# A change to a kernel

A Trainium2 kernel in Tile. Each change is traced through the code before it is run; then its result is given, and at the end why.

## The inputs

From the reference program:

~~~python
D_MODEL = 1024
BATCH = 1
SEQ = 256
DEPTH = 2
GRID_W = 64
CTX_LEN = 256
EPS = 1e-6
ROPE_BASE = 10000.0
SSM_HEADS = 16
SSM_HEAD_DIM = 64
SSM_INNER = SSM_HEADS * SSM_HEAD_DIM
SSM_GROUPS = 2
SSM_STATE = 128
SSM_CONV = 5
SSM_CHUNK = 128
SSM_CONV_DIM = SSM_INNER + 2 * SSM_GROUPS * SSM_STATE
SWA_Q_HEADS = 8
SWA_KV_HEADS = 2
SWA_HEAD_DIM = 128
SWA_WINDOW = 128
SWA_BLOCK = 128
MLA_HEADS = 8
MLA_Q_RANK = 384
MLA_KV_RANK = 256
MLA_NOPE = 128
MLA_ROPE = 64
MLA_QK = MLA_NOPE + MLA_ROPE
MLA_V = 128
MLA_Q_BLOCK = 128
N_BRANCH = 3
FFN_HIDDEN = -(-8 * D_MODEL // (3 * 256)) * 256
IN_WIDTHS = (
    SSM_CONV_DIM,
    2 * SSM_HEADS,
    SWA_KV_HEADS * SWA_HEAD_DIM,
    SWA_KV_HEADS * SWA_HEAD_DIM,
    MLA_KV_RANK,
    MLA_ROPE,
    SSM_INNER,
    SWA_Q_HEADS * SWA_HEAD_DIM,
    MLA_Q_RANK,
    N_BRANCH * D_MODEL,
)
N_KV_SPLITS = 6
KV_COLS = sum(IN_WIDTHS[:N_KV_SPLITS])
IN_COLS = sum(IN_WIDTHS)
kernel_name = 'hybrid_ssd_swa_mla_dit_block'
~~~

The reference program's inputs, by name, type and shape:

~~~text
x: float32 [1, 256, 1024]
c: float32 [1, 1024]
ctx: float32 [1, 256, 1024]
c_ctx: float32 [1024]
w_mod: float32 [2, 1024, 6144]
b_mod: float32 [2, 6144]
norm1_g: float32 [2, 1024]
norm2_g: float32 [2, 1024]
w_in: float32 [2, 1024, 7904]
ssm_conv_w: float32 [2, 5, 1536]
ssm_conv_b: float32 [2, 1536]
ssm_dt_bias: float32 [2, 2, 16]
ssm_a_log: float32 [2, 2, 16]
ssm_d: float32 [2, 16]
ssm_norm_g: float32 [2, 1024]
swa_q_norm_g: float32 [2, 128]
swa_k_norm_g: float32 [2, 128]
swa_sink: float32 [2, 8]
mla_q_lat_g: float32 [2, 384]
mla_kv_lat_g: float32 [2, 256]
w_mla_uq: float32 [2, 384, 1536]
w_mla_ukv: float32 [2, 256, 2048]
mla_q_norm_g: float32 [2, 192]
mla_k_norm_g: float32 [2, 192]
w_p_ssm: float32 [2, 1024, 1024]
w_p_swa: float32 [2, 1024, 1024]
w_p_mla: float32 [2, 1024, 1024]
w_out: float32 [2, 1024, 1024]
w_ffn_in: float32 [2, 1024, 5632]
w_ffn_out: float32 [2, 2816, 1024]
~~~

## The kernel

This version passes the check below. Parts that the changes do not touch are left out, as marked.

~~~python
import math
from contextlib import ExitStack
from itertools import chain
import numpy as np
import concourse.bass as bass
import concourse.tile as tile
from concourse import mybir
F32 = mybir.dt.float32
F32R = mybir.dt.float32r
BF16 = mybir.dt.bfloat16
AF = mybir.ActivationFunctionType
ALU = mybir.AluOpType
AX = mybir.AxisListType
PSUM = bass.MemoryType.PSUM
DRAM = bass.MemoryType.DRAM
P = 128
D = 1024
KT = 8
SEQ = 256
CTX = 256
DEPTH = 2
EPS = 1e-6
HID = 2816
HT = HID // P
NH = 8
NSSM = 16
NEG = -1.0e30
SWA_SCALE = 128 ** -0.5
MLA_SCALE = 192 ** -0.5
WB = 1024
NU = 74
NRAW = 4
NHI = 3
AHEAD = 200
LAG = 1
R = (2, 4, 6)
F_MOD = (1.5, 0.1)
F_SSM = (6.0, 6.0)
F_SWA = (((5, 0), (4, 1.3)), ((5, 0), (4, 1.3)))
F_MLA = (((1.5, 2.6), (1.5, 2.6), (1.5, 2.6), (4.6, 0)), ((1.5, 2.6), (1.5, 2.6), (1.5, 2.6), (4.6, 0)))
def weave(main, *fills):
    acc = [0.0] * len(fills)
    for x in main:
        for i, fill in enumerate(fills):
            acc[i] += x[i] if isinstance(x, tuple) else x or 0
            while acc[i] > 0:
                c = next(fill, 1e9) or 0.3
                acc[i] -= abs(c)
                if c < 0:
                    break
def drain(gen):
    for _ in gen:
        pass
class Kern:
    def __init__(self, tc, nc, d, es):
        self.tc, self.nc, self.d, self.es = tc, nc, d, es
        self.n = 0
        self.c = es.enter_context(tc.tile_pool(name="const", bufs=1))
        self.lp = es.enter_context(tc.tile_pool(name="layer", bufs=1))
        self.sm = es.enter_context(tc.tile_pool(name="small", bufs=3))
        self.w = es.enter_context(tc.tile_pool(name="wts", bufs=2))
        self.u = es.enter_context(tc.tile_pool(name="units", bufs=NU))
        self.pp = es.enter_context(tc.tile_pool(name="psum", bufs=4, space=PSUM))
        self.dr = es.enter_context(tc.tile_pool(name="scr", bufs=1, space=DRAM))
    def nm(self, s):
        self.n += 1
        return f"{s}_{self.n}"
    def U(self, dt=F32, name="u"):
        return self.u.tile([P, 512], dt, tag="u", name=self.nm(name))
    def HL(self, name, n=512):
        if n == 512:
            return self.U(F32R, name + "h"), self.U(F32R, name + "l")
        t = self.U(F32R, name)
        return t[:, 0:256], t[:, 256:512]
    def S(self, shape, tag, dt=F32, bufs=None):
        return self.sm.tile(list(shape), dt, tag=tag, name=self.nm(tag), bufs=bufs)
    def PS(self, tag):
        return self.pp.tile([P, 512], F32, tag=tag, name=self.nm(tag), bufs={"mm": 4, "s": 2, "t": 2}[tag])
    def wraw(self, src, n):
        raw = self.w.tile([P, WB], F32, tag="raw", name=self.nm("raw"), bufs=NRAW)
        self.nc.sync.dma_start(raw[:, :n], src)
        return raw
    def wsplit(self, src, n):
        nc = self.nc
        raw = self.wraw(src, n)
        hi = self.w.tile([P, WB], F32R, tag="hi", name=self.nm("hi"), bufs=NHI)
        lo = self.w.tile([P, WB], F32R, tag="lo", name=self.nm("lo"), bufs=NHI)
        with self.tc.high_priority(AHEAD):
            nc.scalar.activation(hi[:, :n], raw[:, :n], AF.Copy)
            nc.vector.tensor_tensor(lo[:, :n], raw[:, :n], hi[:, :n].bitcast(F32), ALU.subtract)
        return hi, lo
    def mm3(self, out, a, b, start, stop):
        mm = self.nc.tensor.matmul
        mm(out, a[0], b[0], start=start, stop=False)
        mm(out, a[0], b[1], start=False, stop=False)
        mm(out, a[1], b[0], start=False, stop=stop)
    def hilo(self, hi, lo, src, scale=None):
        nc = self.nc
        if scale is None:
            nc.scalar.activation(hi, src, AF.Copy)
            nc.vector.tensor_tensor(lo, src, hi.bitcast(F32), ALU.subtract)
        else:
            nc.scalar.activation(hi, src, AF.Identity, scale=scale)
            nc.vector.scalar_tensor_tensor(lo, src, scale, hi.bitcast(F32), ALU.mult, ALU.subtract)
    def rsqrt(self, out, v):
        self.nc.gpsimd.tensor_tensor(out, v, self.mhalf[:, 0 : v.free_size()], ALU.pow)
    def setup(self):
        nc, d, c = self.nc, self.d, self.c
        def load(name, shape, pool=None, dt=F32, src=None):
            t = (pool or c).tile(list(shape), dt, name="c_" + name)
            nc.scalar.dma_start(t, d[name] if src is None else src)
            return t
        self.cT = load("cT", [P, KT, 2])
        self.crowd = [self.U(name="crow") for _ in range(2)]
        for j in range(2):
            nc.scalar.dma_start(self.crowd[j][0:2, :], d["crow"][:, j * 512 : j * 512 + 512])
        self.ident = load("ident", [P, P])
        self.ones = c.tile([P, P], F32, name="ones")
        nc.gpsimd.memset(self.ones, 1.0)
        self.mhalf = c.tile([P, 32], F32, name="mhalf")
        nc.gpsimd.memset(self.mhalf, -0.5)
        th = self.S([P, KT, 2], "cth")
        self.cs = c.tile([P, KT, 2], F32, name="cs")
        nc.scalar.activation(th, self.cT, AF.Tanh, scale=0.5)
        nc.vector.scalar_tensor_tensor(self.cs, th, 1.0, self.cT, ALU.add, ALU.mult)
        nc.vector.tensor_scalar(self.cs, self.cs, 0.5, None, ALU.mult)
        for t in self.crowd:
            th = self.U(name="cth")
            nc.scalar.activation(th[0:2, :], t[0:2, :], AF.Tanh, scale=0.5)
            nc.vector.scalar_tensor_tensor(t[0:2, :], th[0:2, :], 1.0, t[0:2, :], ALU.add, ALU.mult)
            nc.vector.tensor_scalar(t[0:2, :], t[0:2, :], 0.5, None, ALU.mult)
        self.mod = [c.tile([P, 48, 2], F32, name=f"mod{l}") for l in range(DEPTH)]
        self.gm = [[c.tile([P, KT, 2], F32, name=f"gm{l}{i}") for i in range(2)] for l in range(DEPTH)]
        x = self.load_x()
        self.bmod = load("b_mod", [P, DEPTH, 48])
        self.g1 = load("g1", [P, DEPTH, KT])
        self.g2 = load("g2", [P, DEPTH, KT])
        self.triu = load("triu", [P, P])
        self.tril = load("tril", [P, P])
        self.params(0)
        return x
    def masks(self):
        nc, c = self.nc, self.c
        self.identb = c.tile([P, P], BF16, name="identb")
        nc.vector.tensor_copy(self.identb, self.ident)
        self.maskb = c.tile([P, 2, P], BF16, name="maskb")
        nc.vector.tensor_scalar(self.maskb[:, 0, :], self.tril, -NEG, NEG, ALU.mult, ALU.add)
        nc.vector.tensor_scalar(self.maskb[:, 1, :], self.triu, -NEG, NEG, ALU.mult, ALU.add)
    def mod_pe(self, l, ch):
        nc = self.nc
        ps = [self.PS("mm")[0:2, :] for _ in range(2)]
        for k in range(KT):
            raw = self.wraw(self.d["w_mod"][l, ch, k], 1024)
            for j in range(2):
                nc.tensor.matmul(ps[j], self.cs[:, k, :], raw[:, j * 512 : j * 512 + 512], start=(k == 0), stop=(k == KT - 1))
            if k < KT - 1:
                yield
        tp = self.PS("t")
        for j in range(2):
            row = self.U(name="modr")[0:2, :]
            nc.scalar.activation(row, ps[j], AF.Copy)
            for m in range(4):
                o = 2 * (4 * j + m)
                nc.tensor.transpose(tp[:, o : o + 2], row[:, m * P : (m + 1) * P], self.ident[0:2, 0:2])
        o = self.mod[l][:, ch * 8 : ch * 8 + 8, :]
        nc.vector.tensor_copy(o, tp[:, 0:16].rearrange("p (m s) -> p m s", s=2))
        self.mod_end(l, ch)
        yield
    def mod_rows(self):
        nc = self.nc
        sel = self.c.tile([P, 2, P], F32, name="sel")
        self.crow = []
        for s in range(2):
            nc.vector.tensor_copy(sel[0:2, s, :], self.ident[0:2, s : s + 1].to_broadcast([2, P]))
            for j in range(2):
                ps = self.PS("s")
                nc.tensor.matmul(ps, sel[0:2, s, :], self.crowd[j][0:2, :], start=True, stop=True)
                t = self.U(name="crow")
                nc.scalar.activation(t, ps, AF.Copy)
                self.crow.append(t)
    def mod_dve(self, l, ch):
        nc = self.nc
        for m in range(8):
            raw = [self.U(name="mraw") for _ in range(2)]
            for j in range(2):
                nc.sync.dma_start(raw[j], self.d["w_modT"][l, ch, m][:, j * 512 : j * 512 + 512])
            for s in range(2):
                o = self.mod[l][:, ch * 8 + m, s : s + 1]
                for j in range(2):
                    junk = self.S([P, 512], "junk", dt=BF16, bufs=1)
                    nc.vector.tensor_tensor_reduce(junk, raw[j], self.crow[2 * s + j], 1.0,
                                                   o if j else 0.0, ALU.mult, ALU.add, o)
                if m == 7 and s == 1:
                    self.mod_end(l, ch)
                yield 1.0
    def mod_end(self, l, ch):
        nc = self.nc
        o = self.mod[l][:, ch * 8 : ch * 8 + 8, :]
        b = self.bmod[:, l, ch * 8 : ch * 8 + 8].unsqueeze(2).to_broadcast([P, 8, 2])
        nc.vector.tensor_tensor(o, o, b, ALU.add)
        if ch in (1, 4):
            g = (self.g1 if ch == 1 else self.g2)[:, l, :].unsqueeze(2).to_broadcast([P, KT, 2])
            gm = self.gm[l][0 if ch == 1 else 1]
            nc.vector.tensor_scalar(gm, o, 1.0, None, ALU.add)
            nc.vector.tensor_tensor(gm, gm, g, ALU.mult)
        elif ch in (2, 5):
            nc.vector.tensor_scalar(o, o, 0.5, None, ALU.mult)
    def norm(self, l, which, streams, x, accs, hs, rest=None):
        nc = self.nc
        gm = self.gm[l][which]
        sh = self.mod[l][:, which * 24 : which * 24 + 8, :]
        bcs, late = {}, []
        def stats(s):
            acc = accs[s]
            st = self.PS("t")
            for j in range(2):
                nc.tensor.matmul(st[:, j : j + 1], acc[:, j * P : (j + 1) * P], self.ones[:, 0:1], start=True, stop=True)
            v = self.S([P, 2], "nv")
            nc.vector.tensor_scalar(v, st[:, 0:2], 1.0 / D, EPS, ALU.mult, ALU.add)
            bcs[s] = self.S([P, 2], "nrs")
            self.rsqrt(bcs[s], v)
        def factor(s):
            dg = self.U(name="ndg")[:, 0:256]
            for j in range(2):
                nc.vector.tensor_scalar(dg[:, j * P : (j + 1) * P], self.ident, bcs[s][:, j : j + 1], None, ALU.mult)
            bcs[s] = self.PS("t")
            nc.tensor.matmul(bcs[s][:, 0:256], self.ones, dg, start=True, stop=True)
        def part(k, s):
            if k == len(hs):
                hs.append((self.U(F32R, "hh"), self.U(F32R, "hl")))
            c = slice(s * 256, s * 256 + 256)
            t = self.U(name="nt")[:, 0:256]
            nc.vector.scalar_tensor_tensor(t, x(k, s), gm[:, k, s : s + 1], bcs[s][:, 0:256], ALU.mult, ALU.mult)
            hi, lo = hs[k][0][:, c], hs[k][1][:, c]
            nc.scalar.activation(hi, t, AF.Identity, bias=sh[:, k, s : s + 1])
            late.append((lo, t, sh[:, k, s : s + 1], hi, (k, s)))
        if rest is None:
            for s in streams:
                stats(s)
            for s in streams:
                factor(s)
            todo = [(k, s) for k in range(KT) for s in streams]
        else:
            rest[0]()
            stats(0)
            rest[1]()
            factor(0)
            todo = [(k, s) for s in streams for k in range(KT)]
        for i, ks in enumerate(todo):
            part(*ks)
            if rest and i == R[0]:
                rest[2]()
            if rest and i == R[1]:
                stats(1)
            if rest and i == R[2]:
                factor(1)
            if len(late) > 1:
                yield self.norm_lo(*late.pop(0))
        yield self.norm_lo(*late.pop(0))
    def norm_lo(self, lo, t, sh, hi, ks):
        self.nc.vector.scalar_tensor_tensor(lo, t, sh, hi.bitcast(F32), ALU.add, ALU.subtract)
        return ks
    def sq_acc(self, accs, k, s, ap):
        nc = self.nc
        if k == 0:
            if s == 0:
                self.acc = self.U(name="acc")
            accs[s] = self.acc[:, s * 256 : s * 256 + 256]
            nc.scalar.activation(accs[s], ap, AF.Square)
        else:
            sq = self.U(name="nsq")[:, 0:256]
            nc.scalar.activation(sq, ap, AF.Square)
            nc.vector.tensor_tensor(accs[s], accs[s], sq, ALU.add)
    def lin_a(self, src, act, cols):
        ps = self.PS("mm")
        n = cols.stop - cols.start
        hi, lo = self.wsplit(src, 1024)
        for k in range(KT):
            w = slice(k * P, (k + 1) * P)
            self.mm3(ps[:, :n], (hi[:, w], lo[:, w]), (act[k][0][:, cols], act[k][1][:, cols]), k == 0, k == KT - 1)
        return ps[:, :n]
    def lin_as(self, srcs, act, cols):
        n = cols.stop - cols.start
        ws = [self.wsplit(src, 1024) for src in srcs]
        pss = [self.PS("mm")[:, :n] for _ in srcs]
        for k in range(KT):
            w = slice(k * P, (k + 1) * P)
            for ps, (hi, lo) in zip(pss, ws):
                self.mm3(ps, (hi[:, w], lo[:, w]), (act[k][0][:, cols], act[k][1][:, cols]), k == 0, k == KT - 1)
        return pss
    def lin_an(self, srcs, act, norm):
        ws = [self.wsplit(src, 1024) for src in srcs]
        pss = []
        for k, s in norm:
            if not pss:
                pss = [self.PS("mm") for _ in srcs]
            w, c = slice(k * P, (k + 1) * P), slice(s * 256, s * 256 + 256)
            for ps, (hi, lo) in zip(pss, ws):
                self.mm3(ps[:, c], (hi[:, w], lo[:, w]), (act[k][0][:, c], act[k][1][:, c]), k == 0, k == KT - 1)
        return pss
    def lin_b(self, blocks, act, n, tts, whole=False):
        pss = {tt: self.PS("mm") for tt in tts}
        k0, tot = 0, sum(b[1] for b in blocks)
        for src, nk in blocks:
            hi, lo = self.wsplit(src, nk * n)
            for tt in tts:
                for k in range(nk):
                    a = act[k0 + k]
                    c = slice(tt * P, (tt + 1) * P)
                    w = slice(k * n, (k + 1) * n)
                    self.mm3(pss[tt][:, :n], (a[0][:, c], a[1][:, c]), (hi[:, w], lo[:, w]),
                             k0 + k == 0, k0 + k == tot - 1)
            k0 += nk
            if not whole:
                yield len(tts) * nk * 3 * n / 2400
        return pss
    def lin_bn(self, blocks, act, n, norm):
        ws = [(*self.wsplit(src, nk * n), nk) for src, nk in blocks[:-1]]
        pss = []
        def mm(w, i, k, s):
            for tt in (2 * s, 2 * s + 1):
                c = slice(tt * P, (tt + 1) * P)
                w_ = slice(i * n, (i + 1) * n)
                self.mm3(pss[tt][:, :n], (act[k][0][:, c], act[k][1][:, c]), (w[0][:, w_], w[1][:, w_]), k == 0, k == KT - 1)
        k1 = KT - blocks[-1][1]
        for k, s in norm:
            if not pss:
                pss = [self.PS("mm") for _ in range(4)]
# ... lines 329 to 334 left out
            if k == 3 or k == 7:
                yield 0
        w = self.wsplit(blocks[-1][0], blocks[-1][1] * n)
        for s in (0, 1):
            for k in range(k1, KT):
                mm(w, k - k1, k, s)
        return pss
    def lin_t(self, ws, act, n, tt):
        ps = self.PS("mm")
        k0, tot = 0, sum(w[1] for w in ws)
        c = slice(tt * P, (tt + 1) * P)
        for (hi, lo), nk in ws:
            for k in range(nk):
                w = slice(k * n, (k + 1) * n)
                self.mm3(ps[:, :n], (act[k0][0][:, c], act[k0][1][:, c]), (hi[:, w], lo[:, w]), k0 == 0, k0 == tot - 1)
                k0 += 1
        return ps
    def params(self, l):
        nc, d, lp = self.nc, self.d, self.lp
        def load(name, shape):
            t = lp.tile(list(shape), F32, tag="p_" + name, name=self.nm("p_" + name))
            nc.scalar.dma_start(t, d[name][l])
            return t
# ... lines 358 to 363 left out
        a = lp.tile([P, 32], F32, tag="p_a", name=self.nm("a"))
# ... lines 365 to 367 left out
        ns = lp.tile([P, 8], F32, tag="p_ns", name=self.nm("ns"))
# ... lines 369 to 371 left out
    def tables(self, l):
# ... lines 373 to 380 left out
        for i in range(2):
            g = gr[:, 2 * P + i * 64 : 2 * P + (i + 1) * 64]
            gk = lp.tile([P, 64], F32, tag=f"p_gk{i}", name=self.nm("gk"))
            nc.vector.tensor_copy(gk, g)
            p["gkr"].append(gk)
            for key, src, w, g in (("rs", ropes, P, gr[:, i * P : (i + 1) * P]), ("rm", ropem, 64, g)):
                t = lp.tile([P, 2, 2, w], F32, tag=f"p_{key}{i}", name=self.nm(key))
                nc.vector.tensor_tensor(t[:, 0], src[:, 0], g.unsqueeze(1).to_broadcast([P, 2, w]), ALU.mult)
                v = lambda ap: ap.rearrange("p (a b f) -> p a b f", a=2, b=2)
                for b in range(2):
                    for tt in range(2):
                        nc.vector.tensor_tensor(v(t[:, 1, tt])[:, :, b], v(src[:, 1, tt])[:, :, b],
                                                v(g)[:, :, 1 - b], ALU.mult)
                p[key].append(t)
# ... lines 395 to 409 left out
    def attend(self, heads, n):
        nc = self.nc
        def blocks():
            for qts, sink, vt, scale, ys, split, fill in heads:
                hd = len(ys)
                ys.append(None)
                y = self.HL("y", n) if split else self.U(name="y")
                groups = {}
                for i, (score, kts, col) in enumerate(qts):
                    last = i == len(qts) - 1
                    end = last or qts[i + 1][2] // 2 != col // 2
                    fin = (lambda hd=hd, ys=ys, y=y: ys.__setitem__(hd, y)) if last else None
                    yield score, kts, col, sink, vt, y, groups, end, split, fin, scale, fill
# ... lines 423 to 425 left out
        while True:
            lag.append(cur)
            old, cur, new = lag.pop(0), new, next(it, None)
            if not (old or cur or new or pv or any(lag)):
                return
            if old:
                pt, kts = old[0], old[1][1]
                tp = self.PS("t")
                for i in range(len(kts)):
                    nc.tensor.transpose(tp[:, i * P : (i + 1) * P], pt[:, i * P : (i + 1) * P], self.ident)
            if new:
                score, kts, sink, scale, fill = new[0], new[1], new[3], new[10], new[11]
# ... lines 438 to 449 left out
            if old:
                _, kts, col, _, vt, y, groups, end, split, fin, *_ = old[1]
                g = col // 2
                if g not in groups:
                    groups[g] = [(self.U(F32R, "pth"), self.U(F32R, "ptl")) for _ in range(len(kts) // 2)]
                for j, (ph, pl) in enumerate(groups[g]):
                    o = lambda x: x.rearrange("p (k q) -> p k q", k=2)[:, :, (col % 2) * P : (col % 2) * P + P]
                    self.hilo(o(ph), o(pl), tp[:, j * 256 : j * 256 + 256].rearrange("p (k q) -> p k q", k=2))
                if end:
                    pv.append((groups.pop(g), kts, g, vt, y, split, fin))
# ... lines 460 to 476 left out
    def attend_pv(self, pts, kts, g, vt, y, split, fin):
        O = self.PS("mm")
        for i, k in enumerate(kts):
            c = slice((i % 2) * 256, (i % 2) * 256 + 256)
            self.mm3(O[:, 0:256], vt(k), (pts[i // 2][0][:, c], pts[i // 2][1][:, c]), i == 0, i == len(kts) - 1)
        c = slice(g * 256, g * 256 + 256)
        if split:
            self.hilo(y[0][:, c], y[1][:, c], O[:, 0:256])
        else:
            self.nc.scalar.activation(y[:, c], O[:, 0:256], AF.Copy)
        if fin:
            fin()
    def ssm_inproj(self, l, h, norm):
# ... lines 490 to 499 left out
        blocks = [(d["w_ckd"][l, i], 2) for i in range(4)]
        if norm is None:
            pss = yield from self.lin_b(blocks, h, 352, tts)
        else:
            pss = yield from self.lin_bn(blocks, h, 352, norm)
        for tt in tts:
            ps = pss[tt]
# ... lines 507 to 543 left out
        ps = self.PS("t")
        f3 = lambda ap: ap.rearrange("p (t h) -> p t h", t=4)
        nc.tensor.matmul(f3(ps[:, 0:64]), self.triu, da[:, :, 0, :], start=True, stop=True)
        nc.tensor.matmul(f3(ps[:, 64:128]), self.tril, da[:, :, 1, :], start=True, stop=True)
        nc.tensor.matmul(ps[:, 128:256], self.ones, da.rearrange("p t d h -> p (t d h)"), start=True, stop=True)
        fg = self.fg = d4(0, 2)
        for i in range(2):
# ... lines 551 to 564 left out
        ps = self.PS("t")
        nc.tensor.transpose(ps[:, 0:P], fg.rearrange("p t d h -> p (t d h)"), self.ident)
        nc.vector.tensor_copy(fgT, ps[:, 0:P])
        scr = self.scr = self.dr.tile([P, P], F32, tag="scr", name=self.nm("scr"))
# ... lines 569 to 576 left out
        def first(m):
            n = cols(m).stop
            ps = self.lin_a(self.d["w_xbc"][l, m], h, cols(m))
            x, v = xv[m] = self.U(name="cx"), self.U(name="cv")
            def out():
                nc.scalar.activation(x[:, :n], ps, AF.Copy)
                nc.scalar.activation(v[:, :n], ps, AF.Identity, scale=w[:, m, 2:3], bias=p["convb"][:, m : m + 1])
            return out
        def second(m):
            n = cols(m).stop
            x, v = xv[m]
            r3 = lambda t: t[:, :n].rearrange("p (s t) -> p s t", s=n // 256)
            for j in (0, 1, 3, 4):
                i, o = slice(max(0, j - 2), 256 + min(0, j - 2)), slice(max(0, 2 - j), 256 + min(0, 2 - j))
                nc.vector.scalar_tensor_tensor(r3(v)[:, :, o], r3(x)[:, :, i], w[:, m, j : j + 1], r3(v)[:, :, o], ALU.mult, ALU.add)
            t = th[m] = self.U(name="cth")
            nc.scalar.activation(t[:, :n], v[:, :n], AF.Tanh)
        def third(m):
            n = cols(m).stop
            t, v = th.pop(m), xv[m][1]
            nc.vector.scalar_tensor_tensor(v[:, :n], t[:, :n], 1.0, v[:, :n], ALU.add, ALU.mult)
            if m >= 10:
                self.cTt[m - 10] = v
            elif m >= 8:
                self.bT[m - 8] = v
# ... lines 602 to 633 left out
    def zproj(self, l, h, tts):
        nc = self.nc
        self.z = {}
        for g in range(2):
            pss = yield from self.lin_b([(self.d["w_z"][l, g, i], 2) for i in range(4)], h, 512, tts)
            for tt in tts:
                t = self.U(name="z")
                nc.scalar.activation(t, pss[tt], AF.Tanh, scale=0.5)
                nc.vector.scalar_tensor_tensor(t, t, 1.0, pss[tt], ALU.add, ALU.mult)
                self.z[tt, g] = t
# ... lines 644 to 654 left out
        def state_x(i):
            if i < len(chains):
                g, tt, dr, _, _ = chains[i]
                xd = xds[i] = self.U(name="xd")
                nc.gpsimd.tensor_tensor(v8(xd), v8(self.xs[tt, g]), b64(self.wd[:, tt, dr, hs(g)]), ALU.mult)
# ... lines 660 to 674 left out
        def loads(i):
            if i < len(steps):
                g, tt, q = steps[i]
                eb[i] = [self.U(name="ef"), self.U(name="eb")]
                for dr in range(2):
                    r0 = tt * 32 + dr * 16 + 8 * g + 4 * q
                    nc.sync.dma_start(e3(eb[i][dr]), self.scr[r0 : r0 + 4, :].partition_broadcast(P))
# ... lines 682 to 702 left out
        def second(i):
            g, tt, q = steps[i]
            e, cb = eb[i], tile_[g, tt]
            for j in range(4):
                hh = 8 * g + 4 * q + j
                sl = e[1][:, j * P : (j + 1) * P]
                nc.vector.scalar_tensor_tensor(sl, cb[:, 1], self.dt[:, tt, 1, hh : hh + 1], sl, ALU.mult, ALU.add)
            nc.vector.tensor_tensor(e[0], e[0], e[1], ALU.mult)
# ... lines 711 to 731 left out
        def fourth(i):
            g, tt, q = steps[i]
            if q == 1:
                for u in yos.pop((g, tt)):
                    nc.gpsimd.tensor_tensor(self.xs[tt, g], self.xs[tt, g], u, ALU.add)
        def fifth(i):
            g, tt, q = steps[i]
            if q == 1:
                z = self.z[tt, g]
                nc.vector.tensor_tensor(z, z, self.xs[tt, g], ALU.mult)
                sq = self.U(name="sq")
                nc.scalar.activation(sq, z, AF.Square, accum_out=ss[:, tt, g : g + 1])
# ... lines 744 to 767 left out
    def ssm_out(self, tts):
# ... lines 769 to 782 left out
        for m in range(KT):
# ... lines 784 to 786 left out
            yh, yl = self.HL("yt", n * P)
            self.hilo(yh[:, : n * P], yl[:, : n * P], ps[:, : n * P], scale=p["ssm_ng"][:, m : m + 1])
            ys.append((yh, yl))
            yield
    def swa_kv(self, l, h):
# ... lines 792 to 797 left out
        for tt in range(4):
# ... lines 799 to 801 left out
            for j in range(2):
                nc.scalar.activation(sq[:, 0:P], pss[tt][:, j * P : (j + 1) * P], AF.Square, accum_out=ss[:, tt, j : j + 1])
            self.hilo(vh[tt // 2][:, o], vl[tt // 2][:, o], pss[tt][:, 256:512])
        v = ss.rearrange("p a b -> p (a b)")
        nc.vector.tensor_scalar(v, v, 1.0 / P, EPS, ALU.mult, ALU.add)
# ... lines 807 to 818 left out
        for g in range(2):
            ps = self.PS("t")
            for tt in range(4):
                src = (ro if tt < 2 else kr[1])[:, (tt % 2) * 256 + g * P : (tt % 2) * 256 + g * P + P]
                nc.tensor.transpose(ps[:, tt * P : (tt + 1) * P], src, self.ident)
            kh, kl = self.U(F32R, "kTh"), self.U(F32R, "kTl")
            self.hilo(kh[:, 0:256], kl[:, 0:256], ps[:, 0:256])
            self.hilo(kh[:, 256:512], kl[:, 256:512], ps[:, 256:512], scale=p["gswa"][:, 1:2])
            self.kT.append((kh, kl))
        self.vs = (vh, vl)
    def swa_q(self, l, h, g, tts):
# ... lines 830 to 855 left out
        for i in range(4):
            ps = self.PS("t")
            for tt in tts:
                nc.tensor.transpose(ps[:, tt * P : (tt + 1) * P], qr[tt][:, i * P : (i + 1) * P], self.ident)
            qh, ql = self.HL("qT", n)
            self.hilo(qh[:, 0:256], ql[:, 0:256], ps[:, 0:256])
            if n == 512:
                self.hilo(qh[:, 256:512], ql[:, 256:512], ps[:, 256:512], scale=p["gswa"][:, 0:1])
            qT.append((qh, ql))
            yield 0.2 * len(tts)
        self.qT[g] = qT
    def swa_heads(self, l, g, tts):
# ... lines 868 to 871 left out
        def vt(k):
            o = slice((k % 2) * 256 + g * P, (k % 2) * 256 + g * P + P)
            return vh[k // 2][:, o], vl[k // 2][:, o]
        def score(i, tt):
            c = slice(tt * P, (tt + 1) * P)
            def f(ps, nk):
                k0 = 0 if tt < 2 else 256
                a = (qT[i][0][:, c], qT[i][1][:, c])
                self.mm3(ps[:, :nk], a, (kh[:, k0 : k0 + nk], kl[:, k0 : k0 + nk]), True, tt >= 2)
                if tt < 2:
                    o = slice((1 - tt) * P, (1 - tt) * P + P)
                    nc.tensor.matmul(ps[:, o], self.identb, self.maskb[:, tt, :], start=False, stop=True)
            return f
        for i in range(4):
# ... lines 886 to 888 left out
    def mla_prep(self, l, h, tts):
        nc, p = self.nc, self.p
        self.ckT = []
        for j in range(2):
            ps = self.PS("t")
            for tt in range(4):
                nc.tensor.transpose(ps[:, tt * P : (tt + 1) * P], self.lat[tt][:, j * P : (j + 1) * P], self.ident)
            a, b = self.U(F32R, "ckh"), self.U(F32R, "ckl")
            self.hilo(a, b, ps, scale=p["glat"][:, 3 + j : 4 + j])
            self.ckT.append((a, b))
        kro, tmp = self.U(name="kro"), self.U(name="rt")
# ... lines 900 to 904 left out
        ps = self.PS("t")
        for tt in range(4):
            nc.tensor.transpose(ps[:, tt * P : (tt + 1) * P], kro[:, tt * P : (tt + 1) * P], self.ident)
        kh, kl = self.U(F32R, "krh"), self.U(F32R, "krl")
        self.hilo(kh, kl, ps)
        self.kr = (kh, kl)
        yield 2.6
# ... lines 912 to 927 left out
        for j in range(3):
            ps = self.PS("t")
            for tt in tts:
                nc.tensor.transpose(ps[:, tt * P : (tt + 1) * P], cq[tt][:, j * P : (j + 1) * P], self.ident)
            a, b = self.HL("cq", n * P)
            self.hilo(a[:, : n * P], b[:, : n * P], ps[:, : n * P], scale=p["glat"][:, j : j + 1])
            cqT.append((a, b))
        self.cqT = cqT
        yield 2.0
    def mla_pair(self, l, hp, tts):
        nc, p = self.nc, self.p
        n = len(tts) * P
        ws = [(self.wsplit(self.d["w_ukv"][l, hp], 1024), 2)]
        vh = [self.U(F32R, "vh") for _ in range(2)]
        vl = [self.U(F32R, "vl") for _ in range(2)]
        kr = [self.U(name="kraw") for _ in range(2)]
        ss = self.S([P, 4, 2], "ssk", bufs=1)
        for tt in range(4):
# ... lines 946 to 952 left out
            nc.scalar.activation(o3(kr[tt // 2]), pv[:, :, 0, :], AF.Copy)
            self.hilo(o3(vh[tt // 2]), o3(vl[tt // 2]), pv[:, :, 1, :])
            if tt < 3:
                yield 1.3
# ... lines 957 to 960 left out
        yield -1.3
        ws = [(self.wsplit(self.d["w_uq"][l, hp][:, 0:768], 768), 2), (self.wsplit(self.d["w_uq"][l, hp][:, 768:1152], 384), 1)]
        qr = {}
        ss = self.S([P, 4, 4], "ssq", bufs=1)
# ... lines 965 to 984 left out
        for j in range(2):
            ps = self.PS("t")
            for tt in range(4):
                nc.tensor.transpose(ps[:, tt * P : (tt + 1) * P],
                                    kr[tt // 2][:, (tt % 2) * 256 + j * P : (tt % 2) * 256 + j * P + P], self.ident)
            kh, kl = self.U(F32R, "kTh"), self.U(F32R, "kTl")
            self.hilo(kh, kl, ps, scale=p["gmla"][:, 1:2])
            kT.append((kh, kl))
            yield -0.9
# ... lines 994 to 1008 left out
        for j in range(2):
            ps = self.PS("t")
            for tt in tts:
                nc.tensor.transpose(ps[:, tt * P : (tt + 1) * P], qr[tt][:, j * P : (j + 1) * P], self.ident)
            a, b = self.HL("qT", n)
            self.hilo(a[:, :n], b[:, :n], ps[:, :n], scale=p["gmla"][:, 0:1])
            qT.append((a, b))
            yield 0.2 * nt
        for j in range(2):
            ps = self.PS("t")
            for tt in tts:
                nc.tensor.transpose(ps[:, tt * P : (tt + 1) * P], rot[tt][:, j].rearrange("p c w -> p (c w)"), self.ident)
            a = self.U(F32R, "qR")
            nc.scalar.activation(a[:, :n], ps[:, :n], AF.Copy)
# ... lines 1023 to 1026 left out
    def mla_heads(self, l, hp, tts):
# ... lines 1028 to 1030 left out
        def head(j):
            kh, kl = kT[j]
            def vt(k):
                o = slice((k % 2) * 256 + j * P, (k % 2) * 256 + j * P + P)
                return vh[k // 2][:, o], vl[k // 2][:, o]
            def score(tt):
                c = slice(tt * P, (tt + 1) * P)
                def f(ps, nk):
                    k0 = 0 if tt < 2 else 256
                    ks = slice(k0, k0 + nk)
                    self.mm3(ps[:, :nk], (qT[j][0][:, c], qT[j][1][:, c]), (kh[:, ks], kl[:, ks]), True, False)
                    nc.tensor.matmul(ps[:, :nk], qR[j][:, c], rh[:, ks], start=False, stop=False)
                    nc.tensor.matmul(ps[:, :nk], qR[j][0:64, c], rl[0:64, ks], start=False, stop=True)
                return f
            return [(score(tt), (0, 1, 2, 3) if tt < 2 else (2, 3), tt) for tt in tts], None, vt
        for j in range(2):
            yield head(j)
    def gates(self, l, b, h, cols, out):
        nc = self.nc
        n = cols.stop - cols.start
        for m in range(KT):
            ps = self.lin_a(self.d["w_g"][l, b * 8 + m], h, cols)
            if n == 512:
                t = self.U(name="gate")
                nc.scalar.activation(t, ps, AF.Tanh, scale=0.5)
                o = self.dr.tile([P, 512], F32, tag=f"gate{b}{m}", name=self.nm("gated"))
# ... lines 1057 to 1064 left out
            yield n / 100
    def fetch(self, src, name):
        if src.space != DRAM:
            return src
        t = self.U(name=name)
        self.nc.sync.dma_start(t, src)
        return t
    def branch(self, l, b, ys, gates, merged, cols):
        nc = self.nc
        n = cols.stop - cols.start
        ahead = self.lin_as([self.d["w_p"][l, b, m] for m in range(3)], ys, cols) if b == 2 else ()
        for m in range(KT):
            t = self.fetch(gates[m], "gt")
            mg = self.fetch(merged[m], "mg") if b else None
            ps = ahead[m] if m < len(ahead) else self.lin_a(self.d["w_p"][l, b, m], ys, cols)
            nc.vector.scalar_tensor_tensor(t, t, 1.0, ps, ALU.add, ALU.mult)
            if b:
                nc.gpsimd.tensor_tensor(t, t, mg, ALU.add)
            if b == 2:
                hi, lo = self.HL("mg", n)
                self.hilo(hi, lo, t)
                merged[m] = (hi, lo)
            elif n == 512:
                o = self.dr.tile([P, 512], F32, tag=f"merged{b}{m}", name=self.nm("mergedd"))
                nc.gpsimd.dma_start(o, t)
                merged[m] = o
            else:
                merged[m] = t
            yield n / 100
    def split(self, ys, cols):
        out = []
        for y in ys:
            a, b = self.HL("ys", cols.stop)
            self.hilo(a[:, cols], b[:, cols], y[:, cols])
            out.append((a, b))
        return out
    def residual(self, l, ps, ch, m, src, dst, streams, accs):
        for s in streams:
            self.nc.vector.scalar_tensor_tensor(dst(m, s), ps[:, s * 256 : s * 256 + 256], self.mod[l][:, ch * 8 + m, s : s + 1],
                                                src(m, s), ALU.mult, ALU.add)
            if accs is not None:
                self.sq_acc(accs, m, s, dst(m, s))
    def load_x(self):
        xs = []
        for k in range(KT):
            t = self.U(name="x")
            self.nc.scalar.dma_start(t, self.d["xT"][:, k, :])
            xs.append(t)
        return lambda k, s=None: xs[k] if s is None else xs[k][:, s * 256 : s * 256 + 256]
    def layer(self, l, x, accs, rest):
        nc, d = self.nc, self.d
        last = l == DEPTH - 1
        cols = slice(0, 256) if last else slice(0, 512)
        n = cols.stop
        tts = range(2) if last else range(4)
        streams = (0,) if last else (0, 1)
        h = []
        norm = self.norm(l, 0, (0, 1), x, accs, h, rest)
        if rest is None:
            drain(norm)
            norm = None
        gt, merged = [[], [], []], [None] * KT
        gates = lambda b: self.gates(l, b, h, cols, gt[b])
        branch = lambda b, ys: self.branch(l, b, ys, gt[b], merged, cols)
        if l == 0:
            self.masks()
        post = chain(self.ssm_inproj(l, h, norm), self.tables(l))
        for _ in range(5):
            next(post)
        drain(self.ssm_conv(l, h, last, post))
        drain(post)
        fill = chain(self.zproj(l, h, tts), self.swa_kv(l, h), gates(0))
        weave(self.ssm_core(l, tts, F_SSM[l]), fill)
        drain(fill)
        q = [self.swa_q(l, h, g, tts) for g in range(2)]
        out = self.ssm_out(tts)
        for _ in zip(out, q[0]):
            pass
        drain(out)
        drain(q[0])
        for _ in range(5):
            next(q[1])
        ys = self.yssm
        self.pair, self.cqT = {}, None
        mod = iter(())
        if not last:
            self.mod_rows()
            mod = chain(*[self.mod_dve(0, ch) for ch in (2, 4, 3)])
        ysw, ym = [], []
        def branch1():
            while len(ysw) < NH or ysw[-1] is None:
                yield 0.3
            yield from branch(1, self.split(ysw, cols))
        def pairs():
            while self.cqT is None:
                yield -0.1
            for hp in range(4):
                yield from self.mla_pair(l, hp, tts)
        other = chain(branch(0, ys), q[1], self.mla_prep(l, h, tts), gates(1), gates(2), branch1())
        pairs = pairs()
        def heads():
            for g in range(2):
                while g not in self.qT:
                    next(other, None)
                for x in self.swa_heads(l, g, tts):
                    yield *x, SWA_SCALE, ysw, False, (*F_SWA[l][g], F_MOD[0])
            for hp in range(4):
                while self.cqT is None:
                    next(other, None)
                while hp not in self.pair:
                    next(pairs, None)
                for x in self.mla_heads(l, hp, tts):
                    yield *x, MLA_SCALE, ym, True, (*F_MLA[l][hp], F_MOD[1])
        weave(self.attend(heads(), n), other, pairs, mod)
        drain(other)
        drain(mod)
        drain(branch(2, ym))
        mg = merged
        if l == 0:
            x = self.load_x()
        accs = {}
        ahead = self.lin_as([d["w_o"][l, m] for m in range(3)], mg, cols)
        for m in range(KT if last else KT - 2):
            ps = ahead[m] if m < 3 else self.lin_a(d["w_o"][l, m], mg, cols)
            self.residual(l, ps, 2, m, x, x, streams, accs)
            if m == 4 and not last:
                self.mod_rows()
        rest = None
        if not last:
            ms = (KT - 2, KT - 1)
            ws = [self.wsplit(d["w_o"][l, m], 1024) for m in ms]
            pss = [self.PS("mm") for _ in ms]
            def mm(i, s):
                c = slice(s * 256, s * 256 + 256)
                for k in range(KT):
                    w = slice(k * P, (k + 1) * P)
                    self.mm3(pss[i][:, c], [v[:, w] for v in ws[i]], (mg[k][0][:, c], mg[k][1][:, c]), k == 0, k == KT - 1)
            xa, acca = x, accs
            res = lambda i, s: self.residual(l, pss[i], 2, ms[i], xa, xa, (s,), acca)
            for i in range(2):
# ... lines 1205 to 1208 left out
        if not last:
            mod = chain(self.mod_dve(0, 5), *[self.mod_dve(1, ch) for ch in range(6)])
        h = []
        norm = self.norm(l, 1, streams, x, accs, h, rest)
        acts = []
        if last:
            drain(norm)
            ahead = self.lin_as([d["w_fi"][l, j] for j in range(3)], h, cols)
        else:
            ahead = self.lin_an([d["w_fi"][l, j] for j in range(3)], h, norm)
        lin = lambda j: ahead[j] if j < 3 else self.lin_a(d["w_fi"][l, j], h, cols)
        for i in range(HT):
            ps = lin(2 * i)
# ... lines 1222 to 1226 left out
            a, b = self.HL("act", n)
            self.hilo(a[:, :n], b[:, :n], t[:, :n])
            acts.append((a, b))
            for _ in range(4):
                next(mod, None)
        if not last:
            self.params(l + 1)
        xo, accs = x, None
        if l == 0:
            xl = [[self.U(name="xl") for _ in range(4)] for _ in range(2)]
            xo = lambda k, s: xl[s][k // 2][:, (k % 2) * 256 : (k % 2) * 256 + 256]
            accs = {}
        def ws(m):
            for k0, nk in ((0, 8), (8, 8), (16, 6)):
                hi, lo = self.wsplit(d["w_fo"][l, m][:, k0 * P : (k0 + nk) * P], nk * P)
                for k in range(nk):
                    yield hi[:, k * P : (k + 1) * P], lo[:, k * P : (k + 1) * P]
        def mm(ps, w, k, c):
            self.mm3(ps[:, c], w, (acts[k][0][:, c], acts[k][1][:, c]), k == 0, k == HT - 1)
        for m in range(KT if last else KT - 1):
            ps = self.PS("mm")
            for k, w in enumerate(ws(m)):
                mm(ps, w, k, cols)
            self.residual(l, ps, 5, m, x, xo, streams, accs)
            for _ in range(4):
                next(mod, None)
        if last:
            return xo, accs, None
        drain(mod)
        ps, ws = self.PS("mm"), list(ws(KT - 1))
        c = slice(0, 256), slice(256, 512)
        for k, w in enumerate(ws):
            mm(ps, w, k, c[0])
        res = lambda s: self.residual(l, ps, 5, KT - 1, x, xo, (s,), accs)
        res(0)
        part = lambda a, b: lambda: [mm(ps, ws[k], k, c[1]) for k in range(a, b)]
        return xo, accs, (part(0, 10), part(10, HT), lambda: res(1))
    def run(self):
        x = self.setup()
        accs = {}
        for k in range(KT):
            t = self.U(name="nsq")
            if k == 0:
                self.acc = t
            self.nc.scalar.activation(t, x(k), AF.Square)
            if k:
                self.nc.vector.tensor_tensor(self.acc, self.acc, t, ALU.add)
        accs = [self.acc[:, s * 256 : s * 256 + 256] for s in range(2)]
        drain(self.mod_pe(0, 1))
        drain(self.mod_pe(0, 0))
        rest = None
        for l in range(DEPTH):
            x, accs, rest = self.layer(l, x, accs, rest)
        for k in range(KT):
            self.nc.sync.dma_start(self.d["out"][:, k, :], x(k, 0))
def trace(tc, nc, d):
    with ExitStack() as es:
        Kern(tc, nc, d, es).run()
def pack(i):
    f = np.float32
    L = DEPTH
    ca = np.ascontiguousarray
    o = {}
    def part(v, *lead):
        return ca(np.moveaxis(v.reshape(*lead, -1, P), -1, -2))
    def wa(w):
        n, k, m = w.shape
        return ca(w.reshape(n, k // P, P, m // P, P).transpose(0, 3, 2, 1, 4)).reshape(n, m // P, P, -1)
    def wb(w, nk):
        n, k, m = w.shape
        return ca(w.reshape(n, k // (P * nk), nk, P, m).transpose(0, 1, 3, 2, 4)).reshape(n, k // (P * nk), P, nk * m)
    xc = np.concatenate([i["x"][0], i["ctx"][0]], axis=0)
    o["xT"] = ca(xc.T.reshape(KT, P, 512).transpose(1, 0, 2))
    o["cT"] = ca(np.stack([i["c"][0], i["c_ctx"]], axis=-1).reshape(KT, P, 2).transpose(1, 0, 2))
    o["w_mod"] = ca(i["w_mod"][0:1, :, 0 : 2 * D].reshape(1, KT, P, 2, D).transpose(0, 3, 1, 2, 4))
    o["w_modT"] = ca(i["w_mod"].transpose(0, 2, 1)).reshape(L, 6, 8, P, D)
    o["crow"] = ca(np.stack([i["c"][0], i["c_ctx"]]))
    o["b_mod"] = ca(part(i["b_mod"], L).transpose(1, 0, 2))
    o["g1"] = ca(part(i["norm1_g"], L).transpose(1, 0, 2))
    o["g2"] = ca(part(i["norm2_g"], L).transpose(1, 0, 2))
    w = i["w_in"]
    cuts = np.cumsum([0, 1536, 32, 256, 256, 256, 64, 1024, 1024, 384, 3072])
    xbc, dt, k, v, ckv, kr, z, q, cq, gt = [w[:, :, cuts[j] : cuts[j + 1]] for j in range(10)]
    o["w_xbc"] = wa(xbc)
    o["w_ckd"] = wb(np.concatenate([ckv, kr, dt], axis=-1), 2)
    o["w_kv"] = wb(np.concatenate([k, v], axis=-1), 2)
# ... lines 1313 to 1336 left out
    def rope(w):
        n = w // 4
        inv = (np.float32(10000.0) ** (-np.arange(n, dtype=f) / np.float32(n))).astype(f)
        t = np.arange(SEQ)
        ang = np.stack([(t // 64).astype(f)[:, None] * inv, (t % 64).astype(f)[:, None] * inv], axis=1)
        c, s = np.cos(ang).astype(f), np.sin(ang).astype(f)
        return np.stack([c, c], axis=2).reshape(SEQ, w), np.stack([-s, s], axis=2).reshape(SEQ, w)
# ... lines 1344 to 1351 left out
def kernel(**inputs):
    import concourse.bacc as _bacc
    from concourse.bass_utils import run_bass_kernel_spmd as _run
    arrays = pack({k: np.asarray(v) for k, v in inputs.items()})
    nc = _bacc.Bacc("TRN2", target_bir_lowering=False, num_devices=1)
    d = {k: nc.dram_tensor("in_" + k, a.shape, mybir.dt.from_np(a.dtype), kind="ExternalInput").ap() for k, a in arrays.items()}
    d["out"] = nc.dram_tensor("out_0", (P, KT, 256), F32, kind="ExternalOutput").ap()
    with tile.TileContext(nc) as tc:
        trace(tc, nc, d)
    r = _run(nc, [{"in_" + k: a for k, a in arrays.items()}], core_ids=[0])
    got = r.results[0]["out_0"]
    return np.ascontiguousarray(got.transpose(2, 1, 0).reshape(1, SEQ, D))
~~~

## The check

Each version is built for the chip and then run in the instruction-level simulator with its race detector on. The run must end, and the outputs must be finite and agree with the reference within bounds. A version can fail by a data race, a semaphore race, a deadlock, NaN or inf, wrong values, a read of memory that it has not written, or a refusal by the build. The simulator fills memory that was never written with NaN and refuses most reads of bytes that still belong to an earlier tile. Tile gives a tile its slot at its first write; tiles of one tag take their slots in the order in which the code first writes them, while other ready work may be reordered; a deadlock over slots is found when the kernel is built.

## Change 1, to the kernel above

~~~diff
--- before.py
+++ after.py
@@ -80,12 +80,12 @@
         raw = self.w.tile([P, WB], F32, tag="raw", name=self.nm("raw"), bufs=NRAW)
         self.nc.sync.dma_start(raw[:, :n], src)
         return raw
-    def wsplit(self, src, n):
+    def wsplit(self, src, n, ahead=AHEAD):
         nc = self.nc
         raw = self.wraw(src, n)
         hi = self.w.tile([P, WB], F32R, tag="hi", name=self.nm("hi"), bufs=NHI)
         lo = self.w.tile([P, WB], F32R, tag="lo", name=self.nm("lo"), bufs=NHI)
-        with self.tc.high_priority(AHEAD):
+        with self.tc.high_priority(ahead):
             nc.scalar.activation(hi[:, :n], raw[:, :n], AF.Copy)
             nc.vector.tensor_tensor(lo[:, :n], raw[:, :n], hi[:, :n].bitcast(F32), ALU.subtract)
         return hi, lo
@@ -124,6 +124,9 @@
         nc.scalar.activation(th, self.cT, AF.Tanh, scale=0.5)
         nc.vector.scalar_tensor_tensor(self.cs, th, 1.0, self.cT, ALU.add, ALU.mult)
         nc.vector.tensor_scalar(self.cs, self.cs, 0.5, None, ALU.mult)
+        t = self.U(F32R, "csr")
+        self.csr = [t[:, i * 16 : i * 16 + 16].rearrange("p (k s) -> p k s", s=2) for i in range(2)]
+        self.hilo(*self.csr, self.cs)
         for t in self.crowd:
             th = self.U(name="cth")
             nc.scalar.activation(th[0:2, :], t[0:2, :], AF.Tanh, scale=0.5)
@@ -150,9 +153,10 @@
         nc = self.nc
         ps = [self.PS("mm")[0:2, :] for _ in range(2)]
         for k in range(KT):
-            raw = self.wraw(self.d["w_mod"][l, ch, k], 1024)
+            hi, lo = self.wsplit(self.d["w_mod"][l, ch, k], 1024, 10)
             for j in range(2):
-                nc.tensor.matmul(ps[j], self.cs[:, k, :], raw[:, j * 512 : j * 512 + 512], start=(k == 0), stop=(k == KT - 1))
+                w = slice(j * 512, j * 512 + 512)
+                self.mm3(ps[j], [v[:, k, :] for v in self.csr], (hi[:, w], lo[:, w]), k == 0, k == KT - 1)
             if k < KT - 1:
                 yield
         tp = self.PS("t")
@@ -239,6 +243,8 @@
                 stats(s)
             for s in streams:
                 factor(s)
+            if l == 0:
+                yield
             todo = [(k, s) for k in range(KT) for s in streams]
         else:
             rest[0]()
@@ -1121,6 +1127,8 @@
         h = []
         norm = self.norm(l, 0, (0, 1), x, accs, h, rest)
         if rest is None:
+            next(norm)
+            drain(self.mod_pe(0, 0))
             drain(norm)
             norm = None
         gt, merged = [[], [], []], [None] * KT
@@ -1263,8 +1271,7 @@
         return xo, accs, (part(0, 10), part(10, HT), lambda: res(1))
     def run(self):
         x = self.setup()
-        accs = {}
-        for k in range(KT):
+        for k, _ in enumerate(self.mod_pe(0, 1)):
             t = self.U(name="nsq")
             if k == 0:
                 self.acc = t
@@ -1272,8 +1279,6 @@
             if k:
                 self.nc.vector.tensor_tensor(self.acc, self.acc, t, ALU.add)
         accs = [self.acc[:, s * 256 : s * 256 + 256] for s in range(2)]
-        drain(self.mod_pe(0, 1))
-        drain(self.mod_pe(0, 0))
         rest = None
         for l in range(DEPTH):
             x, accs, rest = self.layer(l, x, accs, rest)
~~~

### Trace

1. The diff, in order.
- `wsplit` gains `ahead=AHEAD`, passed to `high_priority`. The tags `raw`/`hi`/`lo` are unchanged (4, 3 and 3 slots).
- `setup` adds one `u` tile "csr" of type F32R. It is viewed as two [128, 8, 2] pieces (columns 0:16 and 16:32), filled by `hilo` from `self.cs`.
- `mod_pe` now takes weights from `wsplit(..., 1024, 10)` and issues `mm3` with `self.csr`. It writes the same two `mm` tiles, rows 0:2.
- `norm` gets a bare `yield` for `l == 0` in the `rest is None` arm, after both `factor` calls.
- `layer` runs `next(norm)`, then `drain(self.mod_pe(0, 0))`, then `drain(norm)`.
- `run` interleaves the square accumulation with `self.mod_pe(0, 1)` and drops the two former drains.

2. `wsplit` default. Do other callers change? All pass two arguments and receive 200 as before. The value 10 alters scheduling priority only. Closed.

3. The csr tile. `self.csr = [t[:, i * 16 : i * 16 + 16].rearrange(...) for i in range(2)]` gives shape [128, 8, 2], equal to `self.cs`. `hilo(hi, lo, src)` does an activation Copy into columns 0:16, then a VectorE subtract of `hi.bitcast(F32)` into columns 16:32. Is cs final by then? The line before, `nc.vector.tensor_scalar(self.cs, self.cs, 0.5, ...)`, is the last writer, and hilo comes after it. Both pieces are fully written before any matmul reads them. The operands are in SBUF with matching shapes. Closed.

4. `mod_pe` matmuls. For k=0, j=0: stationary `csr[0][:, 0, :]` is [128, 2], moving `hi[:, 0:512]`, output `ps[0]` is [2, 512], exactly one bank. `mm3` sets start only on its first product at k=0 and stop only on its third at k=7. Each j has its own `mm` tile, hence its own bank, so neither start flag clears the other group's bits. The Trainium skill's PSUM page limits the clearing to the bank and quadrants written. The three products are hi·hi, hi·lo and lo·hi, the same scheme as the other projections. Both operands are F32R. Values close.
Weight slots: each k takes one hi and one lo of three. Their last readers are the six matmuls of that k, so k=3 waits for k=0's matmuls, which depend on nothing later. Closed.

5. `run`. How many yields has `mod_pe`? `if k < KT - 1: yield` gives 7, and the closing `yield` gives 1, total 8. So `enumerate` yields k = 0..7 and the body sees all of x(0)..x(7). At k=0, `self.acc = t`, then the activation writes it. At k=7 the generator has already traced `mod_end(0, 1)`, which builds `gm[0][0]`. After the eighth body the generator ends. `accs` is set afterwards. Nothing is lost: `gm[0][0]` is written before norm reads it.

6. Which norms meet the new yield? Layer 0's first norm has `rest` None and l = 0, so it yields once. `layer` absorbs that with `next(norm)`. Layer 1's first norm gets the tuple returned by layer 0, so it is in the other arm; layer 1's second has l = 1. Layer 0's second norm feeds `for k, s in norm` in `lin_an`, and a bare None there would fail to unpack. Its `rest` is assigned in lines left out, so that is not claimed either way.

7. Data order of shift. `sh` is a view of `mod[0][:, 0:8, :]`, read first in `part`, after the yield. `drain(self.mod_pe(0, 0))` writes those columns through `nc.vector.tensor_copy(o, tp...)` and `mod_end`. Program order is right, so Tile records the dependency. Closed for data.

8. Slots of PSUM tag `t`, with `bufs={"mm": 4, "s": 2, "t": 2}`. The first writes in code order are:
- tp of mod_pe(0,1): copied to `mod` and released.
- st for s=0 and st for s=1: each read once by `tensor_scalar(v, ...)`, then released.
- `bcs[0] = self.PS("t")` and `bcs[1]`, written by the `self.ones, dg` matmuls in `factor(0)` and `factor(1)`. They take both slots.
- the yield, then tp of mod_pe(0,0).

Who reads bcs? `nc.vector.scalar_tensor_tensor(t, x(k, s), gm..., bcs[s][:, 0:256], ...)` in `part`, for all k = 0..7. So bcs[0] is released only after part(7, 0), and bcs[1] after part(7, 1). The third live tile, tp, gets a slot only after part(7, 0) has read bcs[0]. In the former order tp was copied out before bcs existed, so this pressure is new.

9. Could the sixteen bcs reads run ahead of tp, since they need only x, gm and bcs? Their outputs are `t = self.U(name="nt")`, of tag `u`. In `part(0, 0)` the first writes in tag `u` are nt, then hh of k=0 through `nc.scalar.activation(hi, t, AF.Identity, bias=sh[:, k, s : s + 1])`. Next, part(0, 1) first-writes another nt. Tiles of one tag are first written in code order, so the nt of part(0, 1) cannot be first-written before hh of k=0. The part(0, 1) write, and every later one up to part(7, 0), therefore stands behind that activation. Free slots among the 74 do not help, because the order within the tag is what binds.

10. What does that activation need? `bias=sh[:, 0, 0:1]`, i.e. mod columns of chunk 0. Those need `mod_end(0, 0)`, which needs `tensor_copy(o, tp[:, 0:16])`, which needs the transposes into tp, which need a `t` slot. The chain is:
tp transpose → release of bcs[0] → part(7, 0)'s read → its nt first write → hh(0) first write → sh → tp copy → tp transpose.
It closes on itself. bcs[1] gives the same cycle through part(7, 1).

11. Is there any escape? `high_priority(10)` moves only the splits. Could tp be placed before bcs? Tag `t` too follows code order, and the bcs matmuls are traced before the yield. Taking the `mm` or `s` slots is impossible since tags are separate. The `modr` rows are in tag `u` but are written before part(0, 0), with only the mod matmuls as input, so they pass. No schedule avoids the cycle.

12. Weighing. The csr operands, accumulation flags, loop count and data dependencies hold. The new placement of `mod_pe(0, 0)` between `factor` and `part` asks for three live `t` tiles out of two slots, and the `u` order keeps the holders from finishing early. No numeric fault was found that would be met sooner. The forecast is a slot deadlock, reported when the kernel is built.

Verdict before the run: it deadlocks (chance of passing: 5 in 100).

### Result

The version deadlocked.

~~~text
DeadlockException: Deadlock detected!
Tile sel_8375 (needed by I-8376, InstTensorCopy from kernel.py::178) is waiting for a slot of tag 'sel' (without tag= or offset=, a tile's tag is its name) of pool 'const' (bufs=1); all of that tag's slots are held by sel_3177.
Tile p_convw_2517_10812 (needed by I-10813, InstDMACopy from kernel.py::362) is waiting for a slot of tag 'p_convw' of pool 'layer' (bufs=1); all of that tag's slots are held by p_convw_15_135.
Tile p_convb_2518_10814 (needed by I-10815, InstDMACopy from kernel.py::362) is waiting for a slot of tag 'p_convb' of pool 'layer' (bufs=1); all of that tag's slots are held by p_convb_16_137.
Tile p_rowp_2519_10816 (needed by I-10817, InstDMACopy from kernel.py::362) is waiting for a slot of tag 'p_rowp' of pool 'layer' (bufs=1); all of that tag's slots are held by p_rowp_17_139.
Tile p_ssm_ng_2520_10818 (needed by I-10819, InstDMACopy from kernel.py::362) is waiting for a slot of tag 'p_ssm_ng' of pool 'layer' (bufs=1); all of that tag's slots are held by p_ssm_ng_18_141.
Tile p_gswa_2521_10820 (needed by I-10821, InstDMACopy from kernel.py::362) is waiting for a slot of tag 'p_gswa' of pool 'layer' (bufs=1); all of that tag's slots are held by p_gswa_19_143.
Tile p_gmla_2522_10822 (needed by I-10823, InstDMACopy from kernel.py::362) is waiting for a slot of tag 'p_gmla' of pool 'layer' (bufs=1); all of that tag's slots are held by p_gmla_20_145.
Tile p_glat_2523_10824 (needed by I-10825, InstDMACopy from kernel.py::362) is waiting for a slot of tag 'p_glat' of pool 'layer' (bufs=1); all of that tag's slots are held by p_glat_21_147.
Tile t_97_416 (needed by I-419, InstMatmult from kernel.py::168) is waiting for a slot of tag 't' of pool 'psum' (bufs=2); all of that tag's slots are held by t_68_311, t_70_316.
Tile hi_153_619 (needed by I-621, InstActivation from kernel.py::89) is waiting for a slot of tag 'hi' of pool 'wts' (bufs=3); all of that tag's slots are held by hi_144_529, hi_147_559, hi_150_589.
[cut]
~~~

## Trying a fix

Step 10 found this cycle: t_97, the transpose output of `mod_pe(0, 0)`, waits while `bcs` tiles t_68 and t_70 hold both `t` slots. A repair can supply a third place; tag `s` has two idle slots there, preserving the new overlap.

~~~diff
--- before.py
+++ after.py
@@ -160,5 +160,5 @@
             if k < KT - 1:
                 yield
-        tp = self.PS("t")
+        tp = self.PS("s")
         for j in range(2):
             row = self.U(name="modr")[0:2, :]
~~~

Both `mod_pe` calls precede the printed users of tag `s`, and each tile is released after its `tensor_copy`. The shift columns can then be written while both `bcs` tiles stay live. PSUM still totals 4 + 2 + 2 = 8 banks. The waits for `sel`, `p_*` and `hi` should clear behind it. A remaining risk is `u` pressure from the extra csr tile, though its last reader precedes the parts of the norm. Chance of passing: 91 in 100.

The patched version passed the check.

The run confirms that the single hunk clears the deadlock and that the risk over `u` did not come about; it was not run on a chip. The patch cures the fault by giving `tp` another place, and keeps every part of the change, the split weights and the new overlap included. Another place to mend is the bare `yield`: set between the `stats` and `factor` loops, it would let `tp` pass before the `bcs` tiles, at the cost of tracing `factor` after `mod_pe(0, 0)`; that version was not run.

## Why change 1 failed

The rule that decides the case is in the check's text: tiles of one tag are first written in code order, and a tile gets its slot at its first write. With two slots for `t` in `bufs`, a third tile must wait for the last read of a holder, and here that read stands in the `u` order behind work that needs the third tile. The passing kernel finished `mod_pe(0, 0)` in `run`, before any norm tile existed.

On a chip. The build stops while the instructions are being ordered, so no program exists and nothing reaches a chip.

The trace in hindsight. The forecast of the trace was right, and steps 8 to 10 decided it. Step 6 left open whether layer 0's second norm gets `rest` as None, since the assignment is in left-out lines. The message settles it: a bare None would break `for k, s in norm` while tracing, yet the message names layer 1 parameter tiles, traced later. The patched version's pass bears out the closings of steps 3 to 5, whose lines it keeps but for the tag of `tp`.

To carry over. When a generator is suspended so that another routine runs between a tile's first write and its last read, count the live tiles of each shared tag across the suspension. Then check whether a data dependence, or first-write order in some tag, puts the holders' last reads behind the routine's own result.
